# A change to a kernel

A Trainium2 kernel in Tile. Each change is traced through the code before it is run; then its result is given, and at the end why.

## The inputs

From the reference program:

~~~python
D_MODEL = 1024
BATCH = 1
SEQ = 256
DEPTH = 2
BRANCH_WIDTH = 512
N_BRANCH = 3
CHUNK = 128
GLA_CHUNK = 64
SSM_INNER = BRANCH_WIDTH
SSM_HEAD_DIM = 64
SSM_HEADS = SSM_INNER // SSM_HEAD_DIM
SSM_GROUPS = 2
SSM_STATE = 64
SSM_CONV = 4
SSM_CONV_DIM = SSM_INNER + 2 * SSM_GROUPS * SSM_STATE
RET_HEADS = 8
RET_HEAD_DIM = BRANCH_WIDTH // RET_HEADS
RET_DIM = RET_HEADS * RET_HEAD_DIM
ROPE_BASE = 10000.0
GLA_HEADS = 4
GLA_KEY = BRANCH_WIDTH // 2
GLA_VAL = BRANCH_WIDTH
GLA_KEY_HEAD = GLA_KEY // GLA_HEADS
GLA_VAL_HEAD = GLA_VAL // GLA_HEADS
GLA_RANK = 16
GLA_GATE_NORMALIZER = 16.0
D_FF = 2816
FFN_CONV = 3
IN_SIZES = (SSM_INNER, SSM_CONV_DIM, SSM_HEADS,
            RET_DIM, RET_DIM, RET_DIM, RET_DIM,
            GLA_KEY, GLA_KEY, GLA_VAL, GLA_VAL, GLA_RANK,
            N_BRANCH * D_MODEL)
N_IN = 1288 + 2048 + 1552 + 3072
RMS_EPS = 1e-6
GN_EPS = 1e-5
kernel_name = "hybrid_ssd_retention_gla_convffn"
_drawn_inputs = setup_inputs
def setup_inputs(seed: int = 0) -> dict:
    key = jax.random.key(seed)
    ks = jax.random.split(key, 24)
    L, D = DEPTH, D_MODEL
    nrm = lambda k, shape, scale: jax.random.normal(k, shape, jnp.float32) * scale
    gain = lambda k, shape: 1.0 + 0.02 * jax.random.normal(k, shape, jnp.float32)
    dt0 = jnp.exp(jax.random.uniform(ks[5], (L, SSM_HEADS), jnp.float32, math.log(1e-3), math.log(1e-1)))
    return {
        "x": jax.random.normal(ks[0], (BATCH, SEQ, D), jnp.float32),
        "norm_mix_g": gain(ks[1], (L, D)),
        "w_in": nrm(ks[2], (L, D, N_IN), D ** -0.5),
        "ssm_conv_w": nrm(ks[3], (L, SSM_CONV, SSM_CONV_DIM), SSM_CONV ** -0.5),
        "ssm_conv_b": nrm(ks[4], (L, SSM_CONV_DIM), 0.02),
        "ssm_dt_bias": dt0 + jnp.log(-jnp.expm1(-dt0)),
        "ssm_a_log": jnp.log(jax.random.uniform(ks[6], (L, SSM_HEADS), jnp.float32, 1.0, 16.0)),
        "ssm_d": gain(ks[7], (L, SSM_HEADS)),
        "ssm_norm_g": gain(ks[8], (L, SSM_INNER)),
        "ret_norm_g": gain(ks[9], (L, RET_DIM)),
        "gla_w_alpha2": nrm(ks[10], (L, GLA_RANK, GLA_KEY), GLA_RANK ** -0.5),
        "gla_b_alpha": nrm(ks[11], (L, GLA_KEY), 0.02),
        "gla_norm_g": gain(ks[12], (L, GLA_VAL)),
        "w_branch": nrm(ks[13], (L, N_BRANCH, BRANCH_WIDTH, D), BRANCH_WIDTH ** -0.5),
        "b_gate": nrm(ks[14], (L, N_BRANCH, D), 0.02),
        "w_out": nrm(ks[15], (L, D, D), D ** -0.5),
        "norm_ffn_g": gain(ks[16], (L, D)),
        "w_up": nrm(ks[17], (L, D, 2 * D_FF), D ** -0.5),
        "ffn_conv_w": nrm(ks[18], (L, FFN_CONV, 2 * D_FF), FFN_CONV ** -0.5),
        "ffn_conv_b": nrm(ks[19], (L, 2 * D_FF), 0.02),
        "w_down": nrm(ks[20], (L, D_FF, D), D_FF ** -0.5),
        "norm_f_g": gain(ks[21], (D,)),
    }
def setup_inputs(seed=0):
    import zlib
    import numpy as np
    out = dict(_drawn_inputs(seed))
    spreads = {}
    factors = {'ssm_conv_b': 3.016,
     'ssm_d': 5.953,
     'ssm_norm_g': 4.003,
     'ret_norm_g': 6.458,
     'gla_b_alpha': 8.0,
     'gla_norm_g': 6.543,
     'b_gate': 7.423,
     'norm_ffn_g': 2.957,
     'ffn_conv_b': 2.997,
     'norm_f_g': 2.743}
    for name, (base, spread) in spreads.items():
        noise = np.random.default_rng([zlib.crc32(name.encode()), seed]).standard_normal(out[name].shape)
        drawn = base * np.exp(spread * noise) if base else spread * noise
        out[name] = jnp.asarray(drawn.astype(out[name].dtype))
    for name, factor in factors.items():
        out[name] = (out[name] * factor).astype(out[name].dtype)
    return out
~~~

## The kernel

This version passes the check below. Parts that the changes do not touch are left out, as marked.

~~~python
from contextlib import ExitStack
import numpy as np
import concourse.bass as bass
import concourse.tile as tile
from concourse import mybir
from concourse._compat import with_exitstack
F32 = mybir.dt.float32
F32R = mybir.dt.float32r
I32 = mybir.dt.int32
AF = mybir.ActivationFunctionType
ALU = mybir.AluOpType
AX = mybir.AxisListType
PSUM = bass.MemoryType.PSUM
P = 128
D = 1024
T = 256
L = 2
KT = D // P
DFF = 2816
NF = DFF // P
FFN_LAG = 3
DOWN_END = ((3, 0, 0), (2, 0, 0), (3, 0, 1), (2, 0, 1), (3, 1, 0), (2, 1, 0), (1, 0, 0), (1, 0, 1),
            (3, 1, 1), (2, 1, 1), (1, 1, 0), (1, 1, 1))
CLOSE_END = ((3, 0, 0), (2, 0, 0), (3, 1, 0), (2, 1, 0), (4, 0, 1), (3, 0, 1), (1, 0, 0), (1, 1, 0),
             (4, 1, 1), (3, 1, 1), (2, 1, 1), (2, 0, 1), (1, 0, 1), (1, 1, 1))
LOOK = 5
WARM = 5
LATE = (0, 2, 8, 10, 4, 12, 6, 14)
N = (3, 8, 3, 5, 3, 2)
W = (4, 5, 4, 4, 1, 6, 5, 3, 5, 3, 3, 4, 3, 2, 6, 2, 6, 2, 4, 5, 8)
LOG1P_S = 0.5172772839546543
LOG1P = ((-1.2049802447162148, 0.11629285040593651), (0.5220252657911469, 0.2974621813364158),
         (-0.7399953659695312, 0.7266829301594961), (-0.043988158896055944, 0.87599851566743))
C_Z, C_XBC, C_DT, C_RQ, C_RK, C_RV, C_RG = 0, 512, 1280, 1288, 1800, 2312, 2824
C_GQ, C_GK, C_GV, C_GR, C_LR, C_GATE = 3336, 3592, 3848, 4360, 4872, 4888
PO = {}
_at = 0
for _n, _w in (("mix_g", 8), ("ffn_g", 8), ("b_gate", 24), ("conv_w", 24), ("conv_b", 6),
               ("ssm_g", 4), ("ret_g", 4), ("gla_g", 4), ("b_alpha", 2), ("fconv_w", 132), ("fconv_b", 44),
               ("dt_bias", 8), ("a_log", 8), ("ssm_d", 8)):
    PO[_n] = _at
    _at += _w
NP = _at
PIECE = 1024
FIRST = 512
REST = 9
X_AT = 40
NFIRST = 2
RAW_BUFS = 4
W_BUFS = 6
NEG = -1e30
CO_ID, CO_GM, CO_TRI, CO_RST = 0, 128, 256, 384
NC_CONST = 640
def _chunk_plan():
    plan = []
    def tok(*names):
        for name in names:
            plan.extend([(name, 0, 2048), (name, 1, 2048)])
    def gates(b):
        plan.extend([("gate", 4 * b + j, 2048) for j in range(4)])
    def branch(b):
        plan.extend([("branch", 2 * b + j, 2048) for j in range(2)])
    for j in (2, 0, 1):
        plan.append(("xbc", j, 2048))
    plan.append(("small", 0, 512))
    tok("z")
    gates(0)
    tok("rq", "rk", "rv", "rg")
    branch(0)
    plan += [("gq", 0, 2048), ("gk", 0, 2048)]
    tok("gv", "gr")
    for b in (1, 2):
        gates(b)
        branch(b)
    for j in range(4):
        plan.append(("out", j, 2048))
    for j in range(NF):
        plan += [("up", j, 2048)]
        if j >= FFN_LAG:
            plan += [("down", j - FFN_LAG, 1024)]
    plan += [("down", j, 1024) for j in range(NF - FFN_LAG, NF)]
    return plan
PLAN = _chunk_plan()
PIECES = []
PIECE_AT = {}
for _l in range(L):
    for _n, (_kind, _j, _w) in enumerate(PLAN):
        _step = FIRST if _l == 0 and _n < NFIRST else PIECE
        PIECE_AT[_l, _kind, _j] = len(PIECES), _step
        PIECES += [(_l, _n, _o, min(_step, _w - _o)) for _o in range(0, _w, _step)]
@with_exitstack
def hybrid_trunk(ctx: ExitStack, tc: tile.TileContext, xT_in, x_in, wall, par, wa2, cst, phase, dret, fin, out):
    nc = tc.nc
    cpool = ctx.enter_context(tc.tile_pool(name="cpool", bufs=1))
    wpool = ctx.enter_context(tc.tile_pool(name="wpool", bufs=W_BUFS))
    mix = ctx.enter_context(tc.tile_pool(name="mix", bufs=1))
    tmp = ctx.enter_context(tc.tile_pool(name="tmp", bufs=4))
    sm = ctx.enter_context(tc.tile_pool(name="sm", bufs=2))
    ps = ctx.enter_context(tc.tile_pool(name="ps", bufs=4, space=PSUM))
    xt = cpool.tile([P, 2, D], F32, name="xt")
    params = [cpool.tile([P, NP], F32, name=f"par{l}") for l in range(L)]
    cs = cpool.tile([P, NC_CONST], F32, name="cs")
    ident = cs[:, CO_ID:CO_ID + P]
    rst = cs[:, CO_RST:CO_RST + T]
    tri = cs[:, CO_TRI:CO_TRI + P]
    pick_r = cpool.tile([40, 8], F32R, name="pick_r")
    pick = cpool.tile([P, 8], F32, name="pick")
    ones = cpool.tile([P, T], F32, name="ones")
    nc.gpsimd.memset(ones, 1.0)
    gmask = cpool.tile([P, P], I32, name="gmask")
    lb = cpool.tile([P, 4], F32, name="lb")
    for i, (c, _) in enumerate(LOG1P):
        nc.gpsimd.memset(lb[:, i:i + 1], c)
    slots = []
    for i, n in enumerate((KT, KT, 4)):
        h = cpool.tile([P, n, T], F32R, name=f"slot_h{i}")
        lo = cpool.tile([P, n, T], F32R, name=f"slot_l{i}")
        slots.append((h, lo))
    loaded = {}
    before = {}
    def piece(p):
        while len(loaded) < min(p + 1 + LOOK, len(PIECES)):
# ... lines 123 to 126 left out
            raw = wpool.tile([P, PIECE], F32, name="raw", tag="raw", bufs=RAW_BUFS)
            hi = wpool.tile([P, PIECE], F32R, name="whi", tag="whi")
            lo = wpool.tile([P, PIECE], F32R, name="wlo", tag="wlo")
# ... lines 130 to 138 left out
        return loaded[p]
    def weight(l, kind, idx, k, cols):
        o = k * cols
        p, step = PIECE_AT[l, kind, idx]
        c = slice(o % step, o % step + cols)
        return (a[:, c] for a in piece(p + o // step))
    def mm_tile():
        return ps.tile([P, 512], F32, name="mm", tag="mm", bufs=4)
    def mx_tile():
        return ps.tile([P, 512], F32, name="mx", tag="mx", bufs=4)
    def t_main():
        return tmp.tile([P, 512], F32, name="tm", tag="tm", bufs=4)
    def t_mix():
        return tmp.tile([P, 512], F32, name="tx", tag="tx", bufs=4)
    def tok_tile(tag):
        return mix.tile([P, 2, 512], F32, name=tag, tag=tag)
    def two(a):
        return a.rearrange("p (j t) -> p j t", j=2)
    def bc2(r_bc):
        return r_bc.unsqueeze(1).to_broadcast([P, 2, T])
    def chan_steps(l, kind, idx, act, acc, ks, nk=KT, cols=256, width=256, col0=0):
        ah, al = act
        nj = width // P
        for k in ks:
            wh, wl = weight(l, kind, idx, k, cols)
            for j in range(nj):
                c = slice(col0 + j * P, col0 + (j + 1) * P)
                o = acc[:, j * T:(j + 1) * T]
                first, last = k == 0 and j == 0, k == nk - 1 and j == nj - 1
                nc.tensor.matmul(o, lhsT=wh[:, c], rhs=ah[:, k, :], start=first, stop=False)
                nc.tensor.matmul(o, lhsT=wh[:, c], rhs=al[:, k, :], start=False, stop=False)
                nc.tensor.matmul(o, lhsT=wl[:, c], rhs=ah[:, k, :], start=False, stop=last)
    def chan_major(l, kind, idx, act, nk=KT, **more):
        acc = mm_tile()
        for k in range(0, nk, 2):
            chan_steps(l, kind, idx, act, acc, (k, k + 1), nk, **more)
            if k < nk - 2:
                yield
        return acc
    def chan_two(l, kind, idx, act, take):
        acc = [mm_tile() for _ in range(2)]
        for n in LATE:
            i, k = n // 8, n % 8
            chan_steps(l, kind, idx[i], act, acc[i], (k, k + 1))
            if k == KT - 2:
                take(idx[i], acc[i])
            yield
    def narrow(l, act):
        ah, al = act
        acc = mm_tile()
        both = piece(PIECE_AT[l, "small", 0][0])[0].rearrange("p (k c) -> p k c", c=P)
        for k in range(KT):
            def low():
                nc.tensor.matmul(acc[:64, :T], lhsT=both[:, k, :64], rhs=al[:, k, :], start=False, stop=False)
            if k == KT - 1:
                low()
            nc.tensor.matmul(acc[:, :T], lhsT=both[:, k, :], rhs=ah[:, k, :], start=(k == 0), stop=(k == KT - 1))
            if k < KT - 1:
                low()
        return acc
    def tok_major(l, kind, act, half=0):
        ah, al = act
        acc = [mm_tile() for _ in range(2)]
        for k in range(KT):
            wh, wl = weight(l, kind, 2 * half + k // 4, k % 4, 512)
            for t in range(2):
                c = slice(t * P, (t + 1) * P)
                first, last = k == 0, k == KT - 1
                nc.tensor.matmul(acc[t], lhsT=ah[:, k, c], rhs=wh, start=first, stop=False)
                nc.tensor.matmul(acc[t], lhsT=ah[:, k, c], rhs=wl, start=False, stop=False)
                nc.tensor.matmul(acc[t], lhsT=al[:, k, c], rhs=wh, start=False, stop=last)
            if k < KT - 1:
                yield
        return acc
    def rsqrt(src, n, scale, eps):
        v, y, a = (sm.tile([P, 16], F32, name=q, tag=q, bufs=3)[:, :n] for q in ("rs_v", "rs_y", "rs_a"))
        nc.vector.tensor_scalar(v, src, scale, eps, ALU.mult, ALU.add)
        nc.vector.tensor_scalar(y.bitcast(I32), v.bitcast(I32), -0.5, float(0x5F3759DF), ALU.mult, ALU.add)
        for _ in range(3):
            nc.vector.tensor_tensor(a, y, y, ALU.mult)
            nc.vector.scalar_tensor_tensor(a, a, -0.5, v, ALU.mult, ALU.mult)
            nc.vector.scalar_tensor_tensor(y, a, 1.5, y, ALU.add, ALU.mult)
        return y
    def log1p(e, q, p):
        n = e.shape[-1]
        for i, (_, m) in enumerate(LOG1P):
            qi = q[:, (i % 2) * n:(i % 2 + 1) * n]
            nc.scalar.activation(qi, e, AF.Square, scale=LOG1P_S, bias=lb[:, i:i + 1])
            nc.vector.scalar_tensor_tensor(p, qi, m, p if i else e, ALU.add, ALU.mult)
    def split_scaled(h, lo, src, g):
        nc.scalar.activation(h, src, AF.Copy, scale=g)
        nc.vector.scalar_tensor_tensor(lo, src, g, h.bitcast(F32), ALU.mult, ALU.subtract)
    class Norm:
        def __init__(self, g, slot):
            self.g, self.slot = g, slot
            self.r_bc = None
        def spread(self, src):
            r = rsqrt(src, 2, 1.0 / D, 1e-6)
            rh = sm.tile([P, 2], F32, name="rh", tag="rh")
            nc.vector.tensor_scalar(rh, r, 0.5, None, ALU.mult)
            dg = sm.tile([P, T], F32, name="dg", tag="sq1", bufs=1)
            for t in range(2):
                nc.vector.tensor_scalar(dg[:, t * P:(t + 1) * P], ident, r[:, t:t + 1], None, ALU.mult)
            yield self.late
            pb = mx_tile()
            nc.tensor.matmul(pb[:, :T], lhsT=ones[:, :P], rhs=dg, start=True, stop=True)
            r_bc = sm.tile([P, T], F32, name="r_bc", tag="r_bc", bufs=1)
            nc.scalar.copy(r_bc, pb[:, :T])
            self.r, self.rh, self.r_bc = r, rh, r_bc
    class FirstNorm(Norm):
        late = N[1]
        def __init__(self, g, slot):
            super().__init__(g, slot)
            self.acc = sm.tile([P, 512], F32, name="sqacc", tag="sqacc", bufs=1)
            self.x = [mix.tile([P, 4, T], F32, name="x_t", tag=q) for q in ("m_lo", "m_hi")]
        def ahead(self, j):
            o = 2 * (j % 2)
            x = self.x[j // 2][:, o:o + 2, :]
            nc.sync.dma_start(x, xT_in[:, 2 * j:2 * j + 2, :])
            for i in range(2):
                k = 2 * j + i
                split_scaled(self.slot[0][:, k, :], self.slot[1][:, k, :], x[:, i, :], self.g[:, k:k + 1])
        def square(self, j):
            sq = self.acc if j == 0 else t_main()
            o = 2 * (j % 2)
            nc.scalar.activation(two(sq), self.x[j // 2][:, o:o + 2, :], AF.Square)
            if j:
                nc.gpsimd.tensor_tensor(self.acc, self.acc, sq, ALU.add)
        def factor(self):
            s1 = sm.tile([P, T], F32, name="sq1", tag="sq1", bufs=1)
            nc.gpsimd.tensor_tensor(s1, self.acc[:, :T], self.acc[:, T:], ALU.add)
            yield N[0]
            pv = mx_tile()
            for t in range(2):
                nc.tensor.matmul(pv[:, t:t + 1], lhsT=s1[:, t * P:(t + 1) * P], rhs=ones[:, 0:1],
                                 start=(t == 0), stop=(t == 1))
            yield from self.spread(pv[:, 0:2])
    def grow(ss, c, t, acc):
        x = xt[:, t, 512 * c:512 * c + 512]
        nc.vector.tensor_tensor(x, x, acc, ALU.add)
        sq = t_main()
        nc.scalar.activation(sq, x, AF.Square, accum_out=ss[:, 2 * c + t:2 * c + t + 1])
        return x
    class TokNorm(Norm):
        late = N[4]
        def __init__(self, g, slot):
            super().__init__(g, slot)
            self.ss = sm.tile([P, 4], F32, name="xss", tag="xss")
        def add(self, c, t, acc):
            grow(self.ss, c, t, acc)
        def turn(self, c):
            for q in (2 * c, 2 * c + 1):
                pt = mx_tile()
                for j in range(2):
                    for t in range(2):
                        nc.tensor.transpose(pt[:, j * T + t * P:j * T + (t + 1) * P],
                                            xt[:, t, (2 * q + j) * P:(2 * q + j + 1) * P], ident)
                for j in range(2):
                    k = 2 * q + j
                    split_scaled(self.slot[0][:, k, :], self.slot[1][:, k, :], pt[:, j * T:(j + 1) * T],
                                 self.g[:, k:k + 1])
        def turn_late(self, c):
            self.turn(c)
            yield 1
        def factor(self):
            s2 = sm.tile([P, 2], F32, name="xs2", tag="xs2")
            nc.vector.tensor_tensor(s2, self.ss[:, 0:2], self.ss[:, 2:4], ALU.add)
            yield from self.spread(s2)
    class Final:
        def __init__(self):
            self.g = mix.tile([P, D], F32, name="fin_g", tag="m_lo")
            nc.sync.dma_start(self.g, fin)
            self.ss = sm.tile([P, 4], F32, name="xss", tag="xss")
        def add(self, c, t, acc):
            x = grow(self.ss, c, t, acc)
            eng = nc.vector if c == t == 1 else nc.gpsimd
            eng.tensor_tensor(x, x, self.g[:, 512 * c:512 * c + 512], ALU.mult)
        def finish(self, t):
            s1 = sm.tile([P, 1], F32, name="xs1", tag="xs2")
            nc.vector.tensor_tensor(s1, self.ss[:, t:t + 1], self.ss[:, 2 + t:3 + t], ALU.add)
            r = rsqrt(s1, 1, 1.0 / D, 1e-6)
            for c in range(2):
                x = xt[:, t, 512 * c:512 * c + 512]
                if c:
                    nc.vector.tensor_scalar(x, x, r, None, ALU.mult)
                    nc.sync.dma_start(out[:, t, 512 * c:512 * c + 512], x)
                else:
                    nc.scalar.activation(x, x, AF.Copy, scale=r)
                    nc.scalar.dma_start(out[:, t, 512 * c:512 * c + 512], x)
    class Mixers:
        def __init__(self, l, norm):
            self.l, self.norm = l, norm
            self.pr = params[l]
            self.half = sm.tile([P, 54], F32, name="half", tag="half")
            nc.gpsimd.tensor_scalar(self.half[:, 0:30], self.pr[:, PO["conv_w"]:PO["conv_w"] + 30], 0.5, None,
                                    ALU.mult)
            nc.gpsimd.tensor_scalar(self.half[:, 30:54], self.pc("b_gate", 0, 24), 0.5, None, ALU.mult)
            self.aneg = sm.tile([P, 8], F32, name="aneg", tag="aneg")
            nc.scalar.activation(self.aneg, self.pc("a_log", 0, 8), AF.Exp)
            nc.vector.tensor_scalar(self.aneg, self.aneg, -1.0, None, ALU.mult)
            self.wa = mix.tile([P, T], F32, name="wa", tag="wa")
            nc.gpsimd.memset(self.wa, 0.0)
            for o in (32, 96):
                nc.sync.dma_start(self.wa[o:o + 16, :], wa2[l])
            y_h, y_l = slots[1]
            self.y_dst = [(y_h[:, 0:4, :], y_l[:, 0:4, :]), (y_h[:, 4:8, :], y_l[:, 4:8, :]), slots[2]]
        def pc(self, name, i=0, n=1):
            return self.pr[:, PO[name] + i:PO[name] + i + n]
        def take_xbc(self, b, acc):
            half = self.half
            if not hasattr(self, "xbc"):
                self.xbc = mix.tile([P, 6, T], F32, name="xbc", tag="g_work")
            ub = t_main()
            nc.vector.tensor_tensor(two(ub), two(acc), bc2(self.norm.r_bc), ALU.mult)
            for j in range(2):
                ct = 2 * b + j
# ... lines 355 to 360 left out
            th = t_main()
            xf = self.xbc[:, 2 * b:2 * b + 2, :]
            nc.scalar.activation(two(th), xf, AF.Tanh)
            nc.vector.scalar_tensor_tensor(xf, two(th), 1.0, xf, ALU.add, ALU.mult)
        def take_small(self, acc):
            self.small = mix.tile([P, T], F32, name="small", tag="small")
            nc.vector.tensor_tensor(self.small, acc[:, :T], self.norm.r_bc, ALU.mult)
        def take_silu(self, acc, tag):
            w = tok_tile(tag)
            for t in range(2):
                th = t_main()
                nc.scalar.activation(th, acc[t], AF.Tanh, scale=self.norm.rh[:, t:t + 1])
                nc.vector.scalar_tensor_tensor(w[:, t, :], th, 1.0, acc[t], ALU.add, ALU.mult)
            return w
        def take_value(self, acc, tag):
            v = tok_tile(tag)
            for t in range(2):
                nc.scalar.activation(v[:, t, :], acc[t], AF.Copy, scale=self.norm.r[:, t:t + 1])
            return v
        def take_gate(self, blk, acc):
            gt = tmp.tile([P, 512], F32, name="gt", tag="gt", bufs=4)
            nc.vector.tensor_tensor(two(gt), two(acc), bc2(self.norm.r_bc), ALU.mult)
            for i in range(2):
                c = slice(i * T, (i + 1) * T)
                b = 30 + 2 * blk + i
                nc.scalar.activation(gt[:, c], gt[:, c], AF.Tanh, scale=0.5, bias=self.half[:, b:b + 1])
            return gt
        def take_branch(self, b, pair, gt, acc):
            if not hasattr(self, "merged"):
                self.merged = [mix.tile([P, 1024], F32, name=q, tag=q) for q in ("m_lo", "m_hi")]
            m = self.merged[pair // 2][:, 512 * (pair % 2):512 * (pair % 2) + 512]
            if b == 0:
                nc.vector.scalar_tensor_tensor(m, gt, 1.0, acc, ALU.add, ALU.mult)
                return
            nc.vector.scalar_tensor_tensor(gt, gt, 1.0, acc, ALU.add, ALU.mult)
            nc.gpsimd.tensor_tensor(m, m, gt, ALU.add)
            if b == 2:
                mh, ml = (a[:, 2 * pair:2 * pair + 2, :].rearrange("p k t -> p (k t)") for a in slots[0])
                nc.scalar.activation(mh, m, AF.Copy, scale=0.5)
                nc.vector.scalar_tensor_tensor(ml, m, 0.5, mh.bitcast(F32), ALU.mult, ALU.subtract)
        def branch_operand(self, y, g, dst):
            h, lo = dst
            for c2 in range(2):
                pt = mx_tile()
                for j in range(2):
                    for t in range(2):
                        c = (2 * c2 + j) * P
                        nc.tensor.transpose(pt[:, j * T + t * P:j * T + (t + 1) * P], y[t][:, c:c + P], ident)
                for j in range(2):
                    ct = 2 * c2 + j
                    split_scaled(h[:, ct, :], lo[:, ct, :], pt[:, j * T:(j + 1) * T], self.pc(g, ct))
                yield 1
        def scan_out(self, py, h2, st, v):
            for t in range(2):
                for j in range(2):
                    h = 2 * h2 + j
                    o = py[t][:, 64 * h:64 * h + 64]
                    hv = slice(64 * h, 64 * h + 64)
                    nc.tensor.matmul(o, lhsT=st[:, j, t * P:(t + 1) * P], rhs=v[:, 0, hv], start=(h == 0),
                                     stop=(h == 7 and t == 0))
                    if t:
                        nc.tensor.matmul(o, lhsT=st[:, j, 256:384], rhs=v[:, 1, hv], start=False, stop=(h == 7))
        def grouped(self, rows, groups, rs, t):
            g3 = rows.rearrange("p (g d) -> p g d", g=groups)
            nc.vector.tensor_tensor(g3, g3, rs[:, t * groups:(t + 1) * groups].unsqueeze(2)
                                    .to_broadcast([P, groups, 512 // groups]), ALU.mult)
        def ssm(self):
# ... lines 428 to 433 left out
            u, e, dt, da = (sm.tile([P, 16], F32, name=q, tag=q, bufs=1) for q in ("u", "e", "dt", "da"))
            ncum = sm.tile([P, 2, 40], F32, name="nc", tag="nc", bufs=1)
            nc.gpsimd.memset(ncum, 0.0)
            lq = sm.tile([P, 32], F32, name="lq", tag="lq", bufs=1)
# ... lines 438 to 473 left out
            def decay(h2):
                dec = mix.tile([P, 2, 384], F32, name="dec", tag="st", bufs=2)
# ... lines 476 to 491 left out
            def score(g):
                c = slice(64 * g, 64 * g + 64)
                pt = mx_tile()
                nc.tensor.matmul(pt[:, 0:256], lhsT=xbc[c, 4, 0:P], rhs=xbc[c, 5, :], start=True, stop=False)
                nc.tensor.matmul(pt[:, 256:384], lhsT=xbc[c, 4, P:T], rhs=xbc[c, 5, P:T], start=False, stop=True)
                return pt
            def masked(dec, sc):
                nc.vector.tensor_tensor(dec, dec, sc[:, :384].unsqueeze(1).to_broadcast([P, 2, 384]), ALU.mult)
# ... lines 500 to 520 left out
            ss = sm.tile([P, 16], F32, name="ss", tag="ss")
# ... lines 522 to 534 left out
        def phases(self):
            self.rot = tok_tile("r_a")[:, 0, :]
            nc.sync.dma_start(self.rot, phase)
        def take_rotary(self, a, b, tag):
# ... lines 539 to 542 left out
            qT = mix.tile([P, 4, T], F32, name=tag, tag=tag)
            setattr(self, tag, qT)
            heads = qT.rearrange("p (i b) t -> p i b t", b=2)
            for f in range(2):
                q = tmp.tile([P, 512], F32, name="q", tag="q", bufs=2)
                s = tmp.tile([P, 512], F32, name="s", tag="s", bufs=2)
# ... lines 549 to 554 left out
        def take_rv(self, acc):
            rv = self.rv = self.take_value(acc, "r_b")
            mean = sm.tile([P, 16], F32, name="mean", tag="mean", bufs=1)
            rv3 = rv.rearrange("p t (h d) -> p (t h) d", h=8)
            nc.vector.tensor_reduce(mean, rv3, AX.X, ALU.add)
            nc.vector.tensor_scalar(mean, mean, 1.0 / 64, None, ALU.mult)
            nc.gpsimd.tensor_tensor(rv3, rv3, mean.unsqueeze(2).to_broadcast([P, 16, 64]), ALU.subtract)
        def ret(self):
            qT, kT, rv = self.r_c, self.r_d, self.rv
            def decays(h2):
                st = mix.tile([P, 2, 384], F32, name="st", tag="st", bufs=2)
                nc.sync.dma_start(st, dret[:, 2 * h2:2 * h2 + 2, :])
                return st
            def score(h2, st):
                for j in range(2):
                    c = slice(64 * j, 64 * j + 64)
                    pt = mx_tile()
                    nc.tensor.matmul(pt[:, 0:256], lhsT=kT[c, h2, 0:P], rhs=qT[c, h2, :], start=True, stop=False)
                    nc.tensor.matmul(pt[:, 256:384], lhsT=kT[c, h2, P:T], rhs=qT[c, h2, P:T], start=False, stop=True)
                    nc.vector.tensor_tensor(st[:, j, :], st[:, j, :], pt[:, :384], ALU.mult)
# ... lines 575 to 595 left out
            ss = sm.tile([P, 16], F32, name="ss", tag="ss")
# ... lines 597 to 608 left out
        def take_gqk(self, i, acc):
            if not hasattr(self, "gqk"):
                self.gqk = tok_tile("sg_c")
            nc.vector.scalar_tensor_tensor(two(self.gqk[:, i, :]), two(acc), (0.125, 1.0)[i], bc2(self.norm.r_bc), ALU.mult,
                                           ALU.mult)
        def alpha(self):
            work = mix.tile([P, 3, 512], F32, name="gla_work", tag="g_work")
            la, lp, cm = self.work = [work[:, i, :] for i in range(3)]
            pa = mx_tile()
            for ct in range(2):
                nc.tensor.matmul(pa[:, ct * T:(ct + 1) * T], lhsT=self.wa[:, ct * P:(ct + 1) * P],
                                 rhs=self.small, start=(ct == 0), stop=(ct == 1))
            ea = t_mix()
            for ct in range(2):
                c = slice(ct * T, (ct + 1) * T)
                nc.scalar.activation(ea[:, c], pa[:, c], AF.Abs, bias=self.pc("b_alpha", ct))
                nc.vector.tensor_scalar(la[:, c], pa[:, c], self.pc("b_alpha", ct), 0.0, ALU.add, ALU.min)
            nc.scalar.activation(ea, ea, AF.Exp, scale=-1.0)
            eq = mix.tile([P, 2, 512], F32, name="eq", tag="sg_d")
            log1p(ea, eq.rearrange("p a b -> p (a b)"), lp)
            nc.vector.tensor_tensor(la, la, lp, ALU.subtract)
            for ct in range(2):
                c = slice(ct * T, (ct + 1) * T)
                nc.vector.tensor_tensor_scan(cm[:, c], rst, la[:, c], 0.0, ALU.mult, ALU.add)
            yield 1
        def gla(self):
# ... lines 635 to 647 left out
            cdec = sm.tile([P, 8], F32, name="cdec", tag="cdec", bufs=1)
            nc.scalar.activation(cdec.unsqueeze(2), last, AF.Exp, scale=1.0 / 16)
            sg = mix.tile([P, 2, 4, P], F32, name="sg", tag="r_d")
# ... lines 651 to 675 left out
            state = mix.tile([P, 3, 2, P], F32, name="state", tag="r_c")
# ... lines 677 to 695 left out
            ss = sm.tile([P, 16], F32, name="ss", tag="ss")
            def heads(a, j):
                return a.rearrange("p (c j d) -> p c j d", c=2, j=2)[:, :, j, :]
# ... lines 699 to 725 left out
    tasks = []
    def spawn(gen, wait=0):
        tasks.append([gen, wait])
        return tasks[-1]
    def advance(task):
        try:
            task[1] = next(task[0])
        except StopIteration:
            tasks.remove(task)
    def finish(task):
        while task in tasks:
            advance(task)
    def layer(l, norm):
        mx = Mixers(l, norm)
        x_act = slots[0]
        if l:
            spawn(norm.turn_late(1), N[5])
        factor = spawn(norm.factor(), N[2] if l else N[3])
        def take(b, acc):
            finish(factor)
            mx.take_xbc(b, acc)
        yield from chan_two(l, "xbc", (2, 0), x_act, take)
        acc = yield from chan_major(l, "xbc", 1, x_act)
        mx.take_xbc(1, acc)
        yield
        mx.take_small(narrow(l, x_act))
        ssm = spawn(mx.ssm(), 1)
        yield
        acc = yield from tok_major(l, "z", x_act)
        mx.wz = mx.take_silu(acc, "sg_b")
        yield
        def gates(b):
            gts = []
            for j in range(4):
                acc = yield from chan_major(l, "gate", 4 * b + j, x_act)
                gts.append(mx.take_gate(4 * b + j, acc))
                yield
            return gts
        def branch(b, gts):
            for pair in range(4):
                acc = yield from chan_major(l, "branch", 2 * b + pair // 2, mx.y_dst[b], nk=4, cols=512,
                                            col0=256 * (pair % 2))
                mx.take_branch(b, pair, gts[pair], acc)
                yield
        gts = yield from gates(0)
        mx.phases()
        for kind, tag in (("rq", "r_c"), ("rk", "r_d")):
            a = yield from chan_major(l, kind, 0, x_act)
            yield
            b = yield from chan_major(l, kind, 1, x_act)
            mx.take_rotary(a, b, tag)
            yield
        acc = yield from tok_major(l, "rv", x_act)
        mx.take_rv(acc)
        yield
        finish(ssm)
        ret = spawn(mx.ret(), 1)
        acc = yield from tok_major(l, "rg", x_act)
        mx.wr = mx.take_silu(acc, "r_a")
        yield
        spawn(mx.alpha())
        yield from branch(0, gts)
        for i, kind in enumerate(("gq", "gk")):
            acc = yield from chan_major(l, kind, 0, x_act)
            mx.take_gqk(i, acc)
            yield
        finish(ret)
        gla = spawn(mx.gla())
        acc = yield from tok_major(l, "gv", x_act)
        mx.gv = mx.take_value(acc, "sg_d")
        yield
        acc = yield from tok_major(l, "gr", x_act)
        mx.wg = mx.take_silu(acc, "sg_b")
        yield
        gts = yield from gates(1)
        yield from branch(1, gts)
        gts = yield from gates(2)
        finish(gla)
        yield from branch(2, gts)
        norm = TokNorm(mx.pc("ffn_g", 0, 8), slots[1])
        for c in range(2):
            acc = yield from tok_major(l, "out", slots[0], c)
            for t in range(2):
                norm.add(c, t, acc[t])
            spawn(norm.turn_late(c), N[5])
            if c == 0:
                yield
        fx = slots[1]
        ah, al = slots[2]
        dacc = []
        def activate(j, acc):
            ub = t_main()
            nc.vector.tensor_tensor(two(ub), two(acc), bc2(norm.r_bc), ALU.mult)
            cv = t_main()
            for i in range(2):
                ct = j + NF * i
                u, a = ub[:, i * T:(i + 1) * T], cv[:, i * T:(i + 1) * T]
                nc.scalar.activation(a, u, AF.Identity, scale=mx.pc("fconv_w", 3 * ct + 2), bias=mx.pc("fconv_b", ct))
                for d in (1, 2):
                    nc.vector.scalar_tensor_tensor(a[:, d:], u[:, :T - d], mx.pc("fconv_w", 3 * ct + 2 - d),
                                                   a[:, d:], ALU.mult, ALU.add)
            nc.scalar.activation(cv[:, :T], cv[:, :T], AF.Silu)
            nc.vector.tensor_tensor(cv[:, :T], cv[:, :T], cv[:, T:], ALU.mult)
            nc.scalar.copy(ah[:, j % 4, :], cv[:, :T])
            nc.vector.tensor_tensor(al[:, j % 4, :], cv[:, :T], ah[:, j % 4, :].bitcast(F32), ALU.subtract)
        def add_down(k, c, t, first, last):
            wh, wl = (a[:, 512 * c:512 * c + 512] for a in weight(l, "down", k, 0, D))
            o, a, tok = dacc[2 * c + t], k % 4, slice(t * P, (t + 1) * P)
            nc.tensor.matmul(o, lhsT=ah[:, a, tok], rhs=wh, start=first, stop=False)
            nc.tensor.matmul(o, lhsT=ah[:, a, tok], rhs=wl, start=False, stop=False)
            nc.tensor.matmul(o, lhsT=al[:, a, tok], rhs=wh, start=False, stop=last)
# ... lines 837 to 839 left out
        def take(j, acc):
            finish(factor)
            activate(j, acc)
# ... lines 843 to 865 left out
        norm = FirstNorm(params[0][:, PO["mix_g"]:PO["mix_g"] + 8], slots[0])
# ... lines 867 to 869 left out
        def rest_ahead():
            nc.sync.dma_start(cs, cst)
            nc.vector.tensor_copy(gmask, cs[:, CO_GM:CO_GM + P])
            for o, p, n in ((pick_r, 32, 40), (pick, 64, P)):
                nc.vector.tensor_tensor(o, ident[:n, :8], ident[:n, p:p + 8], ALU.add)
            for j in range(4):
                norm.square(j)
            for l in range(1, L):
                nc.sync.dma_start(params[l], par[l])
        before.update({q + 1: lambda j=q: norm.ahead(j) for q in range(4)})
        before[X_AT] = lambda: nc.sync.dma_start(xt, x_in)
        before[REST] = rest_ahead
# ... lines 882 to 885 left out
    for _ in stream():
        for task in list(tasks):
            task[1] -= 1
            if task[1] <= 0 and task in tasks:
                advance(task)
def _lay_weights(i):
    wall = np.zeros((len(PIECES), P, PIECE), np.float32)
    starts = {"z": C_Z, "rv": C_RV, "rg": C_RG, "gv": C_GV, "gr": C_GR}
    def put(l, kind, j, w):
        k = w.shape[0] // P
        w = w.reshape(k, P, -1).transpose(1, 0, 2).reshape(P, -1)
        p, step = PIECE_AT[l, kind, j]
        for o in range(0, w.shape[1], step):
            wall[p + o // step, :, :min(step, w.shape[1] - o)] = w[:, o:o + step]
    for l in range(L):
        w_in = i["w_in"][l]
        for kind, j, _ in PLAN:
            if kind in starts:
                put(l, kind, j, w_in[512 * j:512 * j + 512, starts[kind]:starts[kind] + 512])
            elif kind in ("xbc", "gq", "gk", "gate"):
                c = {"xbc": C_XBC, "gq": C_GQ, "gk": C_GK, "gate": C_GATE}[kind] + 256 * j
                put(l, kind, j, w_in[:, c:c + 256])
            elif kind in ("rq", "rk"):
                c = C_RQ if kind == "rq" else C_RK
                put(l, kind, j, w_in[:, c:c + 512].reshape(D, 8, 2, 32)[:, :, j].reshape(D, 256))
            elif kind == "small":
                w = np.zeros((D, 64), np.float32)
                w[:, 0:8] = w_in[:, C_DT:C_DT + 8]
                w[:, 32:48] = w_in[:, C_LR:C_LR + 16]
                put(l, kind, j, w)
            elif kind == "branch":
                put(l, kind, j, i["w_branch"][l, j // 2][:, 512 * (j % 2):512 * (j % 2) + 512])
            elif kind == "out":
                put(l, kind, j, i["w_out"][l][512 * (j % 2):512 * (j % 2) + 512, 512 * (j // 2):512 * (j // 2) + 512])
            elif kind == "up":
                w = i["w_up"][l]
                put(l, kind, j, np.concatenate([w[:, P * j:P * j + P], w[:, DFF + P * j:DFF + P * j + P]], 1))
            else:
                put(l, kind, j, i["w_down"][l][P * j:P * j + P])
    return wall
def _lay_params(i):
    par = np.zeros((L, P, NP), np.float32)
    def put(l, name, a):
        par[l, :a.shape[0], PO[name]:PO[name] + a.shape[1]] = a
    def cols(v):
        return v.reshape(-1, P).T
    for l in range(L):
        put(l, "mix_g", cols(i["norm_mix_g"][l]))
        put(l, "ffn_g", cols(i["norm_ffn_g"][l]))
        put(l, "b_gate", cols(i["b_gate"][l].reshape(-1)))
        put(l, "conv_w", i["ssm_conv_w"][l].reshape(4, 6, P).transpose(2, 1, 0).reshape(P, 24))
        put(l, "conv_b", cols(i["ssm_conv_b"][l]))
        put(l, "ssm_g", cols(i["ssm_norm_g"][l]))
        put(l, "ret_g", cols(i["ret_norm_g"][l]))
        put(l, "gla_g", cols(i["gla_norm_g"][l]))
        put(l, "b_alpha", cols(i["gla_b_alpha"][l]))
        put(l, "fconv_w", i["ffn_conv_w"][l].reshape(3, 2 * NF, P).transpose(2, 1, 0).reshape(P, 6 * NF))
        put(l, "fconv_b", cols(i["ffn_conv_b"][l]))
        for name, key in (("dt_bias", "ssm_dt_bias"), ("a_log", "ssm_a_log"), ("ssm_d", "ssm_d")):
            put(l, name, np.broadcast_to(i[key][l].reshape(1, 8), (P, 8)))
    return par
def _constants():
    c = np.zeros((P, NC_CONST), np.float32)
    c[:, CO_ID:CO_ID + P] = np.eye(P)
    half = 32
    inv = (10000.0 ** (-np.arange(half, dtype=np.float32) / half)).astype(np.float32)
    ang = np.arange(T, dtype=np.float32)[:, None] * inv[None, :]
    tabs = [np.tile(f(ang.astype(np.float64)).astype(np.float32).T, (4, 1)) for f in (np.cos, np.sin)]
    s, t = np.arange(P)[:, None], np.arange(P)[None, :]
    c[:, CO_GM:CO_GM + P] = (s <= t) & (s // 64 == t // 64)
    c[:, CO_TRI:CO_TRI + P] = s <= t
# ... lines 957 to 960 left out
    for h in range(8):
        d[:, h, 0:256] = np.where(tt >= s, np.exp(np.maximum(tt - s, 0) * lg[h]), 0.0)
        d[:, h, 256:384] = np.where(t >= s, np.exp(np.maximum(t - s, 0) * lg[h]), 0.0)
    return c, np.concatenate(tabs, 1), (d * 64 ** -0.5).astype(np.float32)
def kernel(**inputs):
    import concourse.bacc as _bacc
    from concourse.bass_utils import run_bass_kernel_spmd as _run
    i = {k: np.asarray(v) for k, v in inputs.items()}
    cst, phase, dret = _constants()
    arrays = {
        "x_t": np.ascontiguousarray(i["x"].reshape(T, KT, P).transpose(2, 1, 0)),
        "x_tok": np.ascontiguousarray(i["x"].reshape(2, P, D).transpose(1, 0, 2)),
        "w_all": _lay_weights(i),
        "params": _lay_params(i),
        "w_alpha2": np.ascontiguousarray(i["gla_w_alpha2"]),
        "consts": cst,
        "phases": phase,
        "ret_decay": dret,
        "fin_g": np.ascontiguousarray(np.broadcast_to(i["norm_f_g"].reshape(1, D), (P, D))),
    }
    nc = _bacc.Bacc("TRN2", target_bir_lowering=False, num_devices=1)
    args = [nc.dram_tensor(n, a.shape, F32, kind="ExternalInput").ap() for n, a in arrays.items()]
    args.append(nc.dram_tensor("out_0_dram", (P, 2, D), F32, kind="ExternalOutput").ap())
    with tile.TileContext(nc) as tc:
        hybrid_trunk(tc, *args)
    r = _run(nc, [arrays], core_ids=[0])
    got = r.results[0]["out_0_dram"]
    return np.ascontiguousarray(got.transpose(1, 0, 2).reshape(1, T, D))
~~~

## The check

Each version is built for the chip and then run in the instruction-level simulator with its race detector on. The run must end, and the outputs must be finite and agree with the reference within bounds. A version can fail by a data race, a semaphore race, a deadlock, NaN or inf, wrong values, a read of memory that it has not written, or a refusal by the build. The simulator fills memory that was never written with NaN and refuses most reads of bytes that still belong to an earlier tile. Tile gives a tile its slot at its first write; tiles of one tag take their slots in the order in which the code first writes them, while other ready work may be reordered; a deadlock over slots is found when the kernel is built.

## Change 1, to the kernel above

~~~diff
--- before.py
+++ after.py
@@ -27,6 +27,7 @@
 WARM = 5
 LATE = (0, 2, 8, 10, 4, 12, 6, 14)
 N = (3, 8, 3, 5, 3, 2)
+M = (6, 2)
 W = (4, 5, 4, 4, 1, 6, 5, 3, 5, 3, 3, 4, 3, 2, 6, 2, 6, 2, 4, 5, 8)
 LOG1P_S = 0.5172772839546543
 LOG1P = ((-1.2049802447162148, 0.11629285040593651), (0.5220252657911469, 0.2974621813364158),
@@ -35,7 +36,7 @@
 C_GQ, C_GK, C_GV, C_GR, C_LR, C_GATE = 3336, 3592, 3848, 4360, 4872, 4888
 PO = {}
 _at = 0
-for _n, _w in (("mix_g", 8), ("ffn_g", 8), ("b_gate", 24), ("conv_w", 24), ("conv_b", 6),
+for _n, _w in (("mix_g", 8), ("ffn_g", 8), ("conv_w", 24), ("conv_b", 6),
                ("ssm_g", 4), ("ret_g", 4), ("gla_g", 4), ("b_alpha", 2), ("fconv_w", 132), ("fconv_b", 44),
                ("dt_bias", 8), ("a_log", 8), ("ssm_d", 8)):
     PO[_n] = _at
@@ -69,9 +70,11 @@
     branch(0)
     plan += [("gq", 0, 2048), ("gk", 0, 2048)]
     tok("gv", "gr")
-    for b in (1, 2):
-        gates(b)
-        branch(b)
+    gates(1)
+    branch(1)
+    for h in range(2):
+        plan.extend([("gate", 8 + 2 * h + j, 2048) for j in range(2)])
+        plan.append(("branch", 4 + h, 2048))
     for j in range(4):
         plan.append(("out", j, 2048))
     for j in range(NF):
@@ -89,7 +92,7 @@
         PIECE_AT[_l, _kind, _j] = len(PIECES), _step
         PIECES += [(_l, _n, _o, min(_step, _w - _o)) for _o in range(0, _w, _step)]
 @with_exitstack
-def hybrid_trunk(ctx: ExitStack, tc: tile.TileContext, xT_in, x_in, wall, par, wa2, cst, phase, dret, fin, out):
+def hybrid_trunk(ctx: ExitStack, tc: tile.TileContext, xT_in, x_in, wall, par, wa2, cst, phase, dret, fin, gbias, out):
     nc = tc.nc
     cpool = ctx.enter_context(tc.tile_pool(name="cpool", bufs=1))
     wpool = ctx.enter_context(tc.tile_pool(name="wpool", bufs=W_BUFS))
@@ -196,18 +199,18 @@
             if k < KT - 1:
                 low()
         return acc
-    def tok_major(l, kind, act, half=0):
+    def tok_major(l, kind, act, chunk=0, nk=KT):
         ah, al = act
         acc = [mm_tile() for _ in range(2)]
-        for k in range(KT):
-            wh, wl = weight(l, kind, 2 * half + k // 4, k % 4, 512)
+        for k in range(nk):
+            wh, wl = weight(l, kind, chunk + k // 4, k % 4, 512)
             for t in range(2):
                 c = slice(t * P, (t + 1) * P)
-                first, last = k == 0, k == KT - 1
+                first, last = k == 0, k == nk - 1
                 nc.tensor.matmul(acc[t], lhsT=ah[:, k, c], rhs=wh, start=first, stop=False)
                 nc.tensor.matmul(acc[t], lhsT=ah[:, k, c], rhs=wl, start=False, stop=False)
                 nc.tensor.matmul(acc[t], lhsT=al[:, k, c], rhs=wh, start=False, stop=last)
-            if k < KT - 1:
+            if k < nk - 1:
                 yield
         return acc
     def rsqrt(src, n, scale, eps):
@@ -329,10 +332,9 @@
         def __init__(self, l, norm):
             self.l, self.norm = l, norm
             self.pr = params[l]
-            self.half = sm.tile([P, 54], F32, name="half", tag="half")
+            self.half = sm.tile([P, 30], F32, name="half", tag="half")
             nc.gpsimd.tensor_scalar(self.half[:, 0:30], self.pr[:, PO["conv_w"]:PO["conv_w"] + 30], 0.5, None,
                                     ALU.mult)
-            nc.gpsimd.tensor_scalar(self.half[:, 30:54], self.pc("b_gate", 0, 24), 0.5, None, ALU.mult)
             self.aneg = sm.tile([P, 8], F32, name="aneg", tag="aneg")
             nc.scalar.activation(self.aneg, self.pc("a_log", 0, 8), AF.Exp)
             nc.vector.tensor_scalar(self.aneg, self.aneg, -1.0, None, ALU.mult)
@@ -377,27 +379,41 @@
             for t in range(2):
                 nc.scalar.activation(v[:, t, :], acc[t], AF.Copy, scale=self.norm.r[:, t:t + 1])
             return v
-        def take_gate(self, blk, acc):
-            gt = tmp.tile([P, 512], F32, name="gt", tag="gt", bufs=4)
-            nc.vector.tensor_tensor(two(gt), two(acc), bc2(self.norm.r_bc), ALU.mult)
-            for i in range(2):
-                c = slice(i * T, (i + 1) * T)
-                b = 30 + 2 * blk + i
-                nc.scalar.activation(gt[:, c], gt[:, c], AF.Tanh, scale=0.5, bias=self.half[:, b:b + 1])
-            return gt
-        def take_branch(self, b, pair, gt, acc):
+        def take_gate(self, b, h, acc):
+            if h == 0:
+                self.gate_b = mix.tile([P, D], F32, name="gate_b", tag="gate_b", bufs=2)
+                nc.sync.dma_start(self.gate_b, gbias[self.l, b])
+            gts = []
+            for t in range(2):
+                gt = tmp.tile([P, 512], F32, name="gt", tag="gt", bufs=4)
+                nc.vector.scalar_tensor_tensor(gt, acc[t], self.norm.r[:, t:t + 1],
+                                               self.gate_b[:, 512 * h:512 * h + 512], ALU.mult, ALU.add)
+                nc.scalar.activation(gt, gt, AF.Tanh, scale=0.5)
+                gts.append(gt)
+            return gts
+        def take_branch(self, b, h, gts, acc):
             if not hasattr(self, "merged"):
-                self.merged = [mix.tile([P, 1024], F32, name=q, tag=q) for q in ("m_lo", "m_hi")]
-            m = self.merged[pair // 2][:, 512 * (pair % 2):512 * (pair % 2) + 512]
-            if b == 0:
-                nc.vector.scalar_tensor_tensor(m, gt, 1.0, acc, ALU.add, ALU.mult)
-                return
-            nc.vector.scalar_tensor_tensor(gt, gt, 1.0, acc, ALU.add, ALU.mult)
-            nc.gpsimd.tensor_tensor(m, m, gt, ALU.add)
-            if b == 2:
-                mh, ml = (a[:, 2 * pair:2 * pair + 2, :].rearrange("p k t -> p (k t)") for a in slots[0])
-                nc.scalar.activation(mh, m, AF.Copy, scale=0.5)
-                nc.vector.scalar_tensor_tensor(ml, m, 0.5, mh.bitcast(F32), ALU.mult, ALU.subtract)
+                self.merged = [mix.tile([P, D], F32, name=q, tag=q) for q in ("m_lo", "m_hi")]
+            for t in range(2):
+                m = self.merged[t][:, 512 * h:512 * h + 512]
+                nc.vector.scalar_tensor_tensor(gts[t] if b else m, gts[t], 1.0, acc[t], ALU.add, ALU.mult)
+            for t in range(2):
+                m = self.merged[t][:, 512 * h:512 * h + 512]
+                if b:
+                    eng = nc.vector if b == 2 and h == 1 and t == 0 else nc.gpsimd
+                    eng.tensor_tensor(m, m, gts[t], ALU.add)
+        def turn(self, h, wait):
+            yield wait
+            for q in (2 * h, 2 * h + 1):
+                pt = mx_tile()
+                for j in range(2):
+                    for t in range(2):
+                        c = (2 * q + j) * P
+                        nc.tensor.transpose(pt[:, j * T + t * P:j * T + (t + 1) * P], self.merged[t][:, c:c + P], ident)
+                mh, ml = (a[:, 2 * q:2 * q + 2, :].rearrange("p k t -> p (k t)") for a in slots[0])
+                nc.scalar.activation(mh, pt, AF.Copy, scale=0.5)
+                nc.vector.scalar_tensor_tensor(ml, pt, 0.5, mh.bitcast(F32), ALU.mult, ALU.subtract)
+                yield 1
         def branch_operand(self, y, g, dst):
             h, lo = dst
             for c2 in range(2):
@@ -754,19 +770,22 @@
         acc = yield from tok_major(l, "z", x_act)
         mx.wz = mx.take_silu(acc, "sg_b")
         yield
+        def gate(b, h):
+            acc = yield from tok_major(l, "gate", x_act, 4 * b + 2 * h)
+            gts = mx.take_gate(b, h, acc)
+            yield
+            return gts
+        def branch(b, h, gts):
+            acc = yield from tok_major(l, "branch", mx.y_dst[b], 2 * b + h, 4)
+            mx.take_branch(b, h, gts, acc)
+            yield
         def gates(b):
-            gts = []
-            for j in range(4):
-                acc = yield from chan_major(l, "gate", 4 * b + j, x_act)
-                gts.append(mx.take_gate(4 * b + j, acc))
-                yield
-            return gts
-        def branch(b, gts):
-            for pair in range(4):
-                acc = yield from chan_major(l, "branch", 2 * b + pair // 2, mx.y_dst[b], nk=4, cols=512,
-                                            col0=256 * (pair % 2))
-                mx.take_branch(b, pair, gts[pair], acc)
-                yield
+            lo = yield from gate(b, 0)
+            hi = yield from gate(b, 1)
+            return lo, hi
+        def branches(b, gts):
+            for h in range(2):
+                yield from branch(b, h, gts[h])
         gts = yield from gates(0)
         mx.phases()
         for kind, tag in (("rq", "r_c"), ("rk", "r_d")):
@@ -784,7 +803,7 @@
         mx.wr = mx.take_silu(acc, "r_a")
         yield
         spawn(mx.alpha())
-        yield from branch(0, gts)
+        yield from branches(0, gts)
         for i, kind in enumerate(("gq", "gk")):
             acc = yield from chan_major(l, kind, 0, x_act)
             mx.take_gqk(i, acc)
@@ -798,13 +817,17 @@
         mx.wg = mx.take_silu(acc, "sg_b")
         yield
         gts = yield from gates(1)
-        yield from branch(1, gts)
-        gts = yield from gates(2)
+        yield from branches(1, gts)
+        gts = yield from gate(2, 0)
         finish(gla)
-        yield from branch(2, gts)
+        yield from branch(2, 0, gts)
+        spawn(mx.turn(0, M[0]))
+        gts = yield from gate(2, 1)
+        yield from branch(2, 1, gts)
+        spawn(mx.turn(1, M[1]))
         norm = TokNorm(mx.pc("ffn_g", 0, 8), slots[1])
         for c in range(2):
-            acc = yield from tok_major(l, "out", slots[0], c)
+            acc = yield from tok_major(l, "out", slots[0], 2 * c)
             for t in range(2):
                 norm.add(c, t, acc[t])
             spawn(norm.turn_late(c), N[5])
@@ -902,8 +925,11 @@
         for kind, j, _ in PLAN:
             if kind in starts:
                 put(l, kind, j, w_in[512 * j:512 * j + 512, starts[kind]:starts[kind] + 512])
-            elif kind in ("xbc", "gq", "gk", "gate"):
-                c = {"xbc": C_XBC, "gq": C_GQ, "gk": C_GK, "gate": C_GATE}[kind] + 256 * j
+            elif kind == "gate":
+                c = C_GATE + 512 * (j // 2)
+                put(l, kind, j, w_in[512 * (j % 2):512 * (j % 2) + 512, c:c + 512])
+            elif kind in ("xbc", "gq", "gk"):
+                c = {"xbc": C_XBC, "gq": C_GQ, "gk": C_GK}[kind] + 256 * j
                 put(l, kind, j, w_in[:, c:c + 256])
             elif kind in ("rq", "rk"):
                 c = C_RQ if kind == "rq" else C_RK
@@ -932,7 +958,6 @@
     for l in range(L):
         put(l, "mix_g", cols(i["norm_mix_g"][l]))
         put(l, "ffn_g", cols(i["norm_ffn_g"][l]))
-        put(l, "b_gate", cols(i["b_gate"][l].reshape(-1)))
         put(l, "conv_w", i["ssm_conv_w"][l].reshape(4, 6, P).transpose(2, 1, 0).reshape(P, 24))
         put(l, "conv_b", cols(i["ssm_conv_b"][l]))
         put(l, "ssm_g", cols(i["ssm_norm_g"][l]))
@@ -977,6 +1002,7 @@
         "phases": phase,
         "ret_decay": dret,
         "fin_g": np.ascontiguousarray(np.broadcast_to(i["norm_f_g"].reshape(1, D), (P, D))),
+        "gate_b": np.ascontiguousarray(np.broadcast_to(i["b_gate"].reshape(L, 3, 1, D), (L, 3, P, D))),
     }
     nc = _bacc.Bacc("TRN2", target_bir_lowering=False, num_devices=1)
     args = [nc.dram_tensor(n, a.shape, F32, kind="ExternalInput").ap() for n, a in arrays.items()]
~~~

### Trace

1. Hunks in order.
- `M = (6, 2)`: waits for the new `turn` tasks.
- `PO` loses `b_gate` (24 columns), so NP goes from 284 to 260.
- Plan: gates for b=2 are split in halves, 2 gate chunks then 1 branch chunk, twice.
- Signature gains `gbias`, a DRAM input.
- `tok_major` takes `chunk` and `nk`.
- `half` goes from 54 to 30 columns and its second multiply goes.
- `take_gate` is token-major. It adds tag `gate_b` ([P, 1024] fp32, bufs=2, mix pool), a sync-queue DMA and a read of `norm.r`.
- `take_branch` is token-major. `turn` transposes `merged` into `slots[0]` through mx tiles.
- The layer flow is `gate`/`branch`, with `gate(2, 1)` after `branch(2, 0)`; `out` gets chunk `2 * c`.
- Host: gate weights are row halves, and `gate_b` is broadcast to (L, 3, P, D).

2. Weights. Does `tok_major` find the right bytes? For gate(b,h), `chunk = 4b+2h` and rows k//4 select chunk 4b+2h or +1. The host puts chunk j at columns `C_GATE + 512*(j//2)`, rows `512*(j%2)`. For j=5, that is column block 2 and rows 512..1023: b=1, h=0, k=4..7. For j=11, it is block 5, lower rows: b=2, h=1. The branch chunk is `2*b+h` with 4 k's. Plan order 8,9,B4,10,11,B5 equals the consumption order, and out chunks 0,1,2,3 match `2*c + k//4`. Closed.

3. Does the gate arithmetic hold? Before: tanh(0.5·acc·r + 0.5·b). Now: `gt = acc*r + gate_b`, then tanh with `scale=0.5`, the same value. In token-major form r is per token, so `r[:, t:t+1]` is the right pointer scalar. Only `acc[t]` is in PSUM, which is legal on VectorE. The bias row is `gbias[l, b]`, and `512*h` picks the half. The last input argument is `gate_b` in `arrays`, and the `gbias` parameter precedes `out`. Closed.

4. Does `turn(0)` overwrite `slots[0]` while `gate(2, 1)` still needs it? Spawned with wait 0, its first advance follows k=0 and sets 6. The count is 5 after k=1, 3 after k=3, 1 after k=5 and 0 after k=6, where q=0 writes chunks 0,1. The remaining k=7 reads only chunk 7. After take_gate, q=1 writes chunks 2,3. Earlier reads precede in program order, so Tile tracks the WAR. Closed on the printed counts; `stream`'s wrapping is left out.

5. Does `turn(1)` write before `out` reads? After k=0 the wait is 2, then 1 after k=1, and q=2 writes chunks 4,5 after k=2. After k=3, q=3 writes 6,7. k=4 reads chunk 4 afterwards. Four transposes fill columns j*T+t*P of one bank; they never accumulate, so each start clearing bits is harmless. Closed.

6. `merged`: b=0 writes `m` from `gts[t]` and `acc[t]`, and later b's add to it. GpSimd touches only SBUF operands. All halves h=0,1 and t=0,1 are written at b=0 before any add. Closed.

7. SBUF space. `gate_b` adds 2 × 4096 = 8192 bytes per partition. Does it fit? Bytes per partition after the change:
- cpool: xt 8192, params 2·260·4 = 2080, cs 2560, pick_r and pick 64, ones 1024, gmask 512, lb 16, slots (8+8+4)·1024·2 = 40960. Sum 55408.
- wpool: raw 4·4096, whi 6·4096, wlo 6·4096. Sum 65536.
- tmp: tm, tx, gt 8192 each; q, s 4096 each. Sum 32768.
- mix: m_lo and m_hi 8192, wa 1024, small 1024, g_work 6144, sg_b/c/d 12288, r_a/b/c/d 16384, st 2·3072 = 6144, gate_b 8192. Sum 59392.

Total without sm: 213104.

8. The sm pool adds sqacc 2048, sq1 1024, r_bc 1024, rs_v/y/a 576, half 240, nc 320, four small tiles 256, lq 128, ss 128, aneg 64, mean 64, and rh, xss, xs2 and cdec, about 96. That is about 5970, giving about 219070. The Trainium skill's SBUF page gives 224 KiB active less 16 KiB of descriptor scratch, about 208 KiB, or 212992 bytes. The four pools alone exceed that by 112 bytes, and with sm the excess is about 6 KB. Left-out lines can only add tags.

9. Does the same count wrongly reject the passing version? Subtract 8192 for gate_b; add 192 for the wider params and 192 for `half`. The result is about 211260, which is under about 208 KiB by about 1.5 KB. The count is consistent with the passing version and puts only the new one over.

10. Lifetime of `norm.r`. It is an `rs_y` tile, bufs=3. Its last reader was `take_value` for gv; it is now `take_gate(2, 1)`. If ssm, ret and gla each call `rsqrt` once (calls left out, though each has an `ss` tile and `grouped` takes `rs`), gla's y is the fourth tile; it would need r's slot only if the y tiles of ssm and ret still held theirs. Can `gate(2, 1)` be moved ahead to release r? Its `mm` tiles must be first written after those of `branch(2, 0)`. That branch's matmuls read `slots[2]`, which gla's output fills after its rsqrt. In that case the circle would close: a slot deadlock. It rests on left-out calls.

11. Other tags. gt: at most 4 live (two halves of two), bufs=4. mm: 2 plus 2 of 4. `gate_b`: b=2 reuses the b=0 slot, whose readers ended earlier. None of these fails.

12. Weighing. The space overrun follows from printed tiles alone and holds on every schedule; the slot circle of step 10 is possible but depends on hidden calls, and would also appear at build. The layout, arithmetic and `turn` timing are sound. The forecast is a build refusal for lack of SBUF, with deadlock as the second candidate.

Verdict before the run: the build refuses it (chance of passing: 4 in 100).

### Result

The version was refused by the build.

~~~text
ValueError: Not enough space for pool "tmp" with 32 kb per partition, max_allocated=0 in MemoryType.SB. There was 31.6875 kb per partition left
  Pool allocated at kernel.py:100
  line 1011, in kernel: hybrid_trunk(tc, *args)
~~~

## Trying a fix

Steps 7 and 8 found this: `tmp` needs 32 kb, 31.6875 remain, and `sm` still follows. The 8192-byte `gate_b` sets it off. Half-width biases fit `sqacc`, idle after `FirstNorm`. Step 10's possible circle goes too: `rh` carries `r`, freeing its `rs_y` slot.

~~~diff
--- before.py
+++ after.py
@@ -238,6 +238,7 @@
         def spread(self, src):
             r = rsqrt(src, 2, 1.0 / D, 1e-6)
-            rh = sm.tile([P, 2], F32, name="rh", tag="rh")
-            nc.vector.tensor_scalar(rh, r, 0.5, None, ALU.mult)
+            rh = sm.tile([P, 4], F32, name="rh", tag="rh")
+            nc.vector.tensor_scalar(rh[:, 0:2], r, 0.5, None, ALU.mult)
+            nc.vector.tensor_copy(rh[:, 2:4], r)
             dg = sm.tile([P, T], F32, name="dg", tag="sq1", bufs=1)
             for t in range(2):
@@ -248,5 +249,5 @@
             r_bc = sm.tile([P, T], F32, name="r_bc", tag="r_bc", bufs=1)
             nc.scalar.copy(r_bc, pb[:, :T])
-            self.r, self.rh, self.r_bc = r, rh, r_bc
+            self.r, self.rh, self.r_bc = rh[:, 2:4], rh[:, 0:2], r_bc
     class FirstNorm(Norm):
         late = N[1]
@@ -381,12 +382,11 @@
             return v
         def take_gate(self, b, h, acc):
-            if h == 0:
-                self.gate_b = mix.tile([P, D], F32, name="gate_b", tag="gate_b", bufs=2)
-                nc.sync.dma_start(self.gate_b, gbias[self.l, b])
+            gate_b = sm.tile([P, 512], F32, name="gate_b", tag="sqacc", bufs=1)
+            nc.sync.dma_start(gate_b, gbias[self.l, b, :, 512 * h:512 * h + 512])
             gts = []
             for t in range(2):
                 gt = tmp.tile([P, 512], F32, name="gt", tag="gt", bufs=4)
                 nc.vector.scalar_tensor_tensor(gt, acc[t], self.norm.r[:, t:t + 1],
-                                               self.gate_b[:, 512 * h:512 * h + 512], ALU.mult, ALU.add)
+                                               gate_b, ALU.mult, ALU.add)
                 nc.scalar.activation(gt, gt, AF.Tanh, scale=0.5)
                 gts.append(gt)
~~~

All 8192 added bytes go: `gate_b` takes the 2048 bytes of `sqacc`, and `rh` at 16 bytes should stay within its padding. Each half's bias is read before the next half's load, so `gate(2, 0)` frees the slot without `gla`. The longer life of `rh` fits two buffers. Remaining risks are a left-out user of `sqacc`, or a fault in the rearranged layer that the space refusal hid. Chance of passing: 84 in 100.

The patched version passed the check.

The pass confirms that the build accepts the pools and that the outputs agree with the reference; the patched version was not run on a chip. It cures the fault by removing the extra storage. It gives up double buffering, so each half's bias load waits for the previous half's readers. The `rh` hunk guards against a circle guessed from left-out `rsqrt` calls; the need for it is not shown.

## Why change 1 failed

The build's own pool check decides: over the SBUF pools open together, each tag's largest tile times its slots must in sum fit one partition's SBUF, whatever the order of execution. The approximate limit is the one that step 8 takes from the Trainium skill's SBUF page. Before the change, the gate bias was 24 columns of `params` and 24 of `half`, one value per partition and channel block, so it needed no full-width tile.

On a chip. The build refuses this version, so no program exists and nothing reaches a chip.

The trace in hindsight. Steps 7 and 8 decided the case, and the refusal is the one forecast. Step 9's check on the passing version also holds.

The slot circle of step 10, the second candidate of step 12, rests on left-out calls. The refusal at the pool shows nothing of that circle, and the patched version moves `norm.r` into `rh`, so its pass does not show whether the circle existed.

The weight layout, gate arithmetic and `turn` timing of steps 2 to 6 stay in the patched version, which passed; the `512 * h` slice of the bias moves from the read into the DMA. The failing version itself was not run.

To carry over. When a change adds or widens an SBUF tile in a kernel near its SBUF limit, add up, over the SBUF pools open together, each tag's largest tile times its bufs in bytes per partition, and test the same sum on the passing version.
